# A change to a kernel

A Trainium2 kernel in Tile. Each change is traced through the code before it is run; then its result is given, and at the end why.

## The inputs

From the reference program:

~~~python
D_MODEL = 2048
BATCH = 1
SEQ = 256
DEPTH = 1
A_HEADS = 8
A_HEAD_DIM = 128
A_WIDTH = A_HEADS * A_HEAD_DIM
CHUNK = 128
B_HEADS = 8
B_HEAD_DIM = 128
B_WIDTH = B_HEADS * B_HEAD_DIM
Q_BLOCK = 128
IN_WIDTH = 2 * A_WIDTH + 3 * B_WIDTH + 2 * D_MODEL
N_EXPERTS = 16
N_GROUPS = 4
EXPERTS_PER_GROUP = N_EXPERTS // N_GROUPS
TOP_K = 2
GROUP_SCORE_K = 2
D_EXPERT = 1024
EXPERT_BLOCK = 128
PLE_DIM = 256
ALPHA = (2 * DEPTH) ** 0.25
DEEPNORM_BETA = (8 * DEPTH) ** -0.25
LN_EPS = 1e-5
kernel_name = "hybrid_gmlp_stickbreak_moe_deepnorm"
_drawn_inputs = setup_inputs
def setup_inputs(seed: int = 0) -> dict:
    key = jax.random.key(seed)
    ks = jax.random.split(key, 24)
    def nrm(k, shape, scale):
        return jax.random.normal(k, shape, jnp.float32) * scale
    return {
        "x": nrm(ks[0], (BATCH, SEQ, D_MODEL), 1.0),
        "p": nrm(ks[1], (DEPTH, BATCH, SEQ, PLE_DIM), 1.0),
        "w_in": nrm(ks[2], (DEPTH, D_MODEL, IN_WIDTH), D_MODEL ** -0.5),
        "gmlp_ln_g": 1.0 + nrm(ks[3], (DEPTH, A_WIDTH), 0.02),
        "gmlp_ln_b": nrm(ks[4], (DEPTH, A_WIDTH), 0.02),
        "gmlp_ws": nrm(ks[5], (DEPTH, A_HEADS, CHUNK, CHUNK), CHUNK ** -0.5),
        "gmlp_bs": 1.0 + nrm(ks[6], (DEPTH, A_HEADS, CHUNK), 0.02),
        "w_out_a": nrm(ks[7], (DEPTH, A_WIDTH, D_MODEL), A_WIDTH ** -0.5),
        "w_out_b": nrm(ks[8], (DEPTH, B_WIDTH, D_MODEL), B_WIDTH ** -0.5),
        "w_o": nrm(ks[9], (DEPTH, D_MODEL, D_MODEL), D_MODEL ** -0.5 * DEEPNORM_BETA),
        "ln1_g": 1.0 + nrm(ks[10], (DEPTH, D_MODEL), 0.02),
        "ln1_b": nrm(ks[11], (DEPTH, D_MODEL), 0.02),
        "router_w": nrm(ks[12], (D_MODEL, N_EXPERTS), D_MODEL ** -0.5),
        "router_bias": nrm(ks[13], (N_EXPERTS,), 0.01),
        "exp_w_gate": nrm(ks[14], (DEPTH, N_EXPERTS, D_MODEL, D_EXPERT), D_MODEL ** -0.5),
        "exp_w_up": nrm(ks[15], (DEPTH, N_EXPERTS, D_MODEL, D_EXPERT), D_MODEL ** -0.5),
        "exp_w_down": nrm(ks[16], (DEPTH, N_EXPERTS, D_EXPERT, D_MODEL), D_EXPERT ** -0.5 * DEEPNORM_BETA),
        "ple_w_gate": nrm(ks[17], (DEPTH, D_MODEL, D_MODEL), D_MODEL ** -0.5),
        "ple_w_proj": nrm(ks[18], (DEPTH, PLE_DIM, D_MODEL), PLE_DIM ** -0.5 * DEEPNORM_BETA),
        "ln2_g": 1.0 + nrm(ks[19], (DEPTH, D_MODEL), 0.02),
        "ln2_b": nrm(ks[20], (DEPTH, D_MODEL), 0.02),
    }
def setup_inputs(seed=0):
    import zlib
    import numpy as np
    out = dict(_drawn_inputs(seed))
    spreads = {}
    factors = {'gmlp_ln_g': 15.434, 'gmlp_ln_b': 12.765, 'gmlp_bs': 5.784, 'ln2_g': 8.471, 'ln2_b': 8.358}
    for name, (base, spread) in spreads.items():
        noise = np.random.default_rng([zlib.crc32(name.encode()), seed]).standard_normal(out[name].shape)
        drawn = base * np.exp(spread * noise) if base else spread * noise
        out[name] = jnp.asarray(drawn.astype(out[name].dtype))
    for name, factor in factors.items():
        out[name] = (out[name] * factor).astype(out[name].dtype)
    return out
~~~

## The kernel

This version passes the check below. Parts that the changes do not touch are left out, as marked.

~~~python
from collections import deque
from contextlib import ExitStack
import concourse.bass as bass
import concourse.tile as tile
from concourse import mybir
from concourse._compat import with_exitstack
F32 = mybir.dt.float32
F32R = mybir.dt.float32r
I32 = mybir.dt.int32
BF = mybir.dt.bfloat16
AF = mybir.ActivationFunctionType
OP = mybir.AluOpType
AX = mybir.AxisListType
PSUM = bass.MemoryType.PSUM
T = 256
D = 2048
DC = 16
NH = 8
NE = 16
NG = 4
CAP = 64
ALPHA = 2.0 ** 0.25
EPS = 1e-5
SCALE = 128.0 ** -0.5
NB = 12
PLE0 = 6
@with_exitstack
def trunk(ctx, tc, I, out):
    nc = tc.nc
    PE, ACT, DVE, POOL, SP = nc.tensor, nc.scalar, nc.vector, nc.gpsimd, nc.sync
    consts = ctx.enter_context(tc.tile_pool(name="consts", bufs=1))
    big = ctx.enter_context(tc.tile_pool(name="big", bufs=NB))
    tp = ctx.enter_context(tc.tile_pool(name="tp", bufs=5))
    psum = ctx.enter_context(tc.tile_pool(name="psum", bufs=4, space=PSUM))
    ctx.enter_context(tc.manual_schedule())
    live = [0]
    def B(name, dt=F32):
        assert live[0] < NB, name
        live[0] += 1
        return big.tile([128, 4096], dt, name=name, tag="big")
    def free(n=1):
        live[0] -= n
    def S(name, dt=F32):
        return tp.tile([128, 512], dt, name=name, tag="t")
    def MM():
        return psum.tile([128, 512], F32, name="mm", tag="mm")
    def AUX():
        return psum.tile([128, 512], F32, name="aux", tag="aux")
    def C(name, shape, dt=F32):
        return consts.tile(shape, dt, name=name)
    loads = []
    tiles = {}
    state = {"next": 0, "reserve": 0, "ahead": 12}
    def spec(key, parts):
        loads.append((key, parts))
    w_in, w_oa, w_ob, w_o = I["w_in"], I["w_out_a"], I["w_out_b"], I["w_o"]
    def spec_in(kind, i, base):
        spec((kind, i), [(slice(0, 4096), w_in[base + i].rearrange("p c f -> p (c f)"))])
    for i in range(4):
        spec_in("vb", i, 16)
# ... lines 61 to 67 left out
    for i in range(8):
        spec_in("ga", i, 20)
        spec_in("gb", i, 28)
        spec(("ab", i), [(slice(0, 2048), w_oa[i].rearrange("p c f -> p (c f)")),
                         (slice(2048, 4096), w_ob[i].rearrange("p c f -> p (c f)"))])
    for i in range(8):
        spec(("wo", i), [(slice(0, 4096), w_o[i].rearrange("p c f -> p (c f)"))])
    wg, wu, wd = I["exp_w_gate"], I["exp_w_up"], I["exp_w_down"]
    def spec_ple(i):
        spec(("ple", i), [(slice(0, 4096), I["ple_w_gate"][i].rearrange("p c f -> p (c f)"))])
    def gu_src(w, e, i):
        return w[e].rearrange("(c p) f -> p c f", p=128)[:, 4 * i:4 * i + 4, :]
    def d_src(e, i):
        return wd[e].rearrange("(c p) f -> p c f", p=128)[:, 2 * i:2 * i + 2, :]
    def d_cols(e, o, n):
        return wd[e].rearrange("(c p) f -> p c f", p=128)[:, :, o:o + n]
    def spec_exp(e):
        for i in range(4):
            spec(("eg", e, i), [(None, gu_src(wg, e, i), 4)])
            spec(("eu", e, i), [(None, gu_src(wu, e, i), 4)])
        for i in range(4):
            if e < NE - 1:
                spec(("ed", e, i), [(None, d_src(e, i), 2)])
            else:
                n = 256 if i < 3 else 128
                spec(("ed", e, i), [(None, d_cols(e, h * 1024 + i * 256 + o, n), 8, (2 * o // n + h) * 8 * n, n)
                                    for o in range(0, 256, n) for h in range(2)])
    for e in range(NE):
        spec_exp(e)
        if e == PLE0 - 1:
            spec(("wp", 0), [(None, I["ple_w_proj"].rearrange("(c p) d -> p c d", p=128), 2)])
        if 0 <= e - PLE0 < 8:
            spec_ple(e - PLE0)
    def keep(n=1):
        state["reserve"] += n
    def BR(name):
        keep(-1)
        return B(name)
    def load_one():
        key, parts = loads[state["next"]]
        t = B("w")
        for p in parts:
            if p[0] is None:
                d = t if len(p) == 3 else t[:, p[3]:p[3] + 8 * p[4]]
                SP.dma_start(d.rearrange("p (c f) -> p c f", c=p[2]), p[1])
            else:
                SP.dma_start(t[:, p[0]], p[1])
        tiles[key] = t
        state["next"] += 1
        state["out"] = state.get("out", 0) + 1
    def prefetch():
        while (state["next"] < len(loads) and live[0] + state["reserve"] < NB
               and state.get("out", 0) < state["ahead"]):
            load_one()
    def take(key):
        while key not in tiles:
            load_one()
        return tiles.pop(key)
    def done():
        free()
        state["out"] -= 1
        prefetch()
    bg = deque()
    def pop_bg(n=1):
        for _ in range(n):
            if bg:
                f = bg.popleft()
                if f:
                    f()
    def drain():
        while bg:
            bg.popleft()()
    ACT_TABLE = "natural_log_exp_and_others"
# ... lines 141 to 157 left out
    POOL.iota(jp, pattern=[[1, 128]], base=0, channel_multiplier=-1, allow_small_or_imprecise_dtypes=True)
    ident = C("ident", [128, 128])
    DVE.tensor_scalar(ident, jp, 0.0, None, op0=OP.is_equal)
    tail = C("tail", [128, 128])
    DVE.tensor_scalar(tail, jp, 0.0, None, op0=OP.is_le)
    capm = C("capm", [128, 128])
    DVE.tensor_scalar(capm, jp, 0.0, None, op0=OP.is_gt)
    before = C("before", [128, 128], BF)
    DVE.tensor_copy(before, capm)
    DVE.tensor_scalar(capm, capm, 4.0e30, -1.0e30, op0=OP.mult, op1=OP.add)
    ones = C("ones", [128, 128])
# ... lines 169 to 171 left out
    slots = C("slots", [128, 2, 64])
    POOL.iota(slots, pattern=[[0, 2], [1, 64]], base=1, channel_multiplier=0, allow_small_or_imprecise_dtypes=True)
# ... lines 174 to 184 left out
    def xsplit(c):
        s = slice(c * 256, (c + 2) * 256)
        h = xh[:, c:c + 2, :].rearrange("p c t -> p (c t)")
        ACT.activation(h, xr[:, s], AF.Copy)
        DVE.tensor_sub(xl[:, c:c + 2, :].rearrange("p c t -> p (c t)"), xr[:, s], h.bitcast(F32))
# ... lines 190 to 196 left out
    def plan(keys):
        for k in keys:
            for p in range(8):
                psplit["list"].append((k, p))
# ... lines 201 to 219 left out
    LA = 3
    def next_piece():
        while len(pieces) <= LA and psplit["i"] < len(psplit["list"]):
            split_next()
        return pieces.popleft()
# ... lines 225 to 250 left out
    def block(f, ops_h, ops_l):
        ps = MM()
        for p in range(8):
            f(ps, p, ops_h, ops_l, p == 0, p == 7, 2 * p)
        return ps
# ... lines 256 to 263 left out
    hs = {}
# ... lines 265 to 279 left out
        hs[h] = (zs, l)
    def att2(h):
        zs, l = hs[h]
        su = AUX()
        PE.matmul(su[:, 0:256], tail, l[:, 0:256], start=True, stop=False, skip_group_check=True)
        PE.matmul(su[:, 128:256], ones, l[:, 256:384], start=False, stop=True, skip_group_check=True)
        PE.matmul(su[:, 256:384], tail, l[:, 256:384], start=True, stop=True, skip_group_check=True)
        DVE.tensor_sub(zs[:, 0:384], zs[:, 0:384], su[:, 0:384])
        ACT.activation(zs[:, 0:384], zs[:, 0:384], AF.Exp)
    def att3(h):
        a, _ = hs.pop(h)
        o = AUX()
        PE.matmul(o[:, 0:256], vbv[:, 0, 0, h * 128:(h + 1) * 128], a[:, 0:256], start=True, stop=False,
                  skip_group_check=True)
        PE.matmul(o[:, 128:256], vbv[:, 0, 1, h * 128:(h + 1) * 128], a[:, 256:384], start=False, stop=True,
                  skip_group_check=True)
        ACT.activation(obx[:, 0, h, :], o[:, 0:256], AF.Copy)
        DVE.tensor_sub(obx[:, 1, h, :], o[:, 0:256], obx[:, 0, h, :].bitcast(F32))
    def att_bg(h0):
        h1 = h0 + 1
        bg.extend([lambda: att1(h0), lambda: att1(h1), lambda: att2(h0), lambda: att2(h1),
                   lambda: att3(h0), lambda: att3(h1)])
    for i in range(4):
        ps = block(xs_piece, xh, xl)
        DVE.tensor_copy(vbv[:, 0, :, i * 256:(i + 1) * 256], ps.rearrange("p (a f) -> p a f", a=2))
    for i in range(4):
        ps = block(ws_piece, xh, xl)
        ACT.activation(qk[:, 0, 2 * i:2 * i + 2, :].rearrange("p h t -> p (h t)"), ps, AF.Copy, scale=SCALE)
        ps = block(ws_piece, xh, xl)
# ... lines 309 to 312 left out
        ps = block(xs_piece, xh, xl)
# ... lines 314 to 326 left out
    POOL.affine_select(wsT, wsT, pattern=[[0, NH], [1, 128]], compare_op=OP.is_ge, fill=0.0, base=0,
                       channel_multiplier=-1)
# ... lines 329 to 334 left out
    def v_gelu(a, k):
        vv = v[:, a, k * 512:(k + 1) * 512]
        ACT.activation(vv, vv, AF.Gelu_apprx_tanh)
    def v_stats():
        for a in range(2):
            for k in range(2):
                DVE.bn_stats(vst[:, a, k, :], v[:, a, k * 512:(k + 1) * 512])
        for a in range(2):
            DVE.bn_aggr(vmv[:, a, :], vst[:, a, :, :])
        DVE.tensor_scalar(vrs, vmv[:, :, 1], EPS, None, op0=OP.add)
        POOL.tensor_tensor(vrs, vrs, half, op=OP.pow)
    def v_norm(a, k):
        ks = slice(k * 512, (k + 1) * 512)
        vv = v[:, a, ks]
        DVE.tensor_scalar(vv, vv, vmv[:, a, 0:1], vrs[:, a:a + 1], op0=OP.subtract, op1=OP.mult)
        DVE.tensor_mul(vv, vv, lng[:, ks])
        DVE.tensor_add(vv, vv, lnb[:, ks])
    two = [(a, k) for a in range(2) for k in range(2)]
    bg.extend([lambda a=a, k=k: v_gelu(a, k) for a, k in two])
    bg.append(v_stats)
    bg.extend([lambda a=a, k=k: v_norm(a, k) for a, k in two])
    for i in range(4):
        ps = block(ws_piece, xh, xl)
        ACT.activation(uT[:, 2 * i:2 * i + 2, :].rearrange("p h t -> p (h t)"), ps, AF.Gelu_apprx_tanh)
    def gate(h):
        f = AUX()
        for a in range(2):
            PE.matmul(f[:, a * 128:(a + 1) * 128], v[:, a, h * 128:(h + 1) * 128], wsT[:, h, :],
                      start=True, stop=True)
        y = S("y")
        DVE.tensor_tensor(y[:, 0:256].rearrange("p (a t) -> p a t", a=2),
                          f[:, 0:256].rearrange("p (a t) -> p a t", a=2),
                          bsB[:, h:h + 1, :].to_broadcast([128, 2, 128]), op=OP.add)
        DVE.tensor_mul(y[:, 0:256], y[:, 0:256], uT[:, h, :])
        ACT.activation(yax[:, 0, h, :], y[:, 0:256], AF.Copy)
        DVE.tensor_sub(yax[:, 1, h, :], y[:, 0:256], yax[:, 0, h, :].bitcast(F32))
    drain()
    for h in range(NH):
        bg.append(lambda h=h: gate(h))
    mixh = mixl = None
    for i in range(8):
# ... lines 376 to 381 left out
        if i == 0:
            drain()
            free(2)
            mixh = B("mixh", F32R).rearrange("p (c t) -> p c t", c=DC)
            mixl = B("mixl", F32R).rearrange("p (c t) -> p c t", c=DC)
        for k, src in ((0, yax), (1, obx)):
            ps = MM()
            for p in range(4):
                ws_piece(ps, p, src[:, 0], src[:, 1], p == 0, p == 3, 2 * p)
            DVE.tensor_mul(sg[k], sg[k], ps)
        POOL.tensor_add(sg[0], sg[0], sg[1])
        mh = mixh[:, 2 * i:2 * i + 2, :].rearrange("p c t -> p (c t)")
        ml = mixl[:, 2 * i:2 * i + 2, :].rearrange("p c t -> p (c t)")
        ACT.activation(mh, sg[0], AF.Copy)
        DVE.tensor_sub(ml, sg[0], mh.bitcast(F32))
    free(4)
    x1 = B("x1").rearrange("p (a d) -> p a d", a=2)
    SP.dma_start(x1, I["x"].rearrange("(a p) d -> p a d", p=128))
    gc = C("gc", [128, 2, DC])
    SP.dma_start(gc[:, 0, :], I["ln1_gT"])
    SP.dma_start(gc[:, 1, :], I["ln1_bT"])
    rw = S("rw").rearrange("p (c e) -> p c e", c=DC)
    DVE.memset(rw, 0.0)
    SP.dma_start(rw[:, :, 0:NE], I["router_w"])
    rb = C("rb", [128, NE])
    SP.dma_start(rb, I["router_bias"].to_broadcast([128, NE]))
    lst = C("lst", [128, 2, 8, 6])
    lmv = C("lmv", [128, 2, 2])
    lrs = C("lrs", [128, 2])
    lnm = C("lnm", [128, 2])
    for i in range(8):
        ps = block(xs_piece, mixh, mixl)
        xb = x1[:, :, i * 256:(i + 1) * 256]
        DVE.scalar_tensor_tensor(xb, xb, ALPHA, ps.rearrange("p (a f) -> p a f", a=2), op0=OP.mult, op1=OP.add)
        for a in range(2):
            DVE.bn_stats(lst[:, a, i, :], x1[:, a, i * 256:(i + 1) * 256])
    free(3)
    xg0 = B("xg")
    prefetch()
    for a in range(2):
        DVE.bn_aggr(lmv[:, a, :], lst[:, a, :, :])
    DVE.tensor_scalar(lrs, lmv[:, :, 1], EPS, None, op0=OP.add)
    POOL.tensor_tensor(lrs, lrs, half, op=OP.pow)
    def busy(n):
        ps = AUX()
        for _ in range(n):
            PE.matmul(ps, ones_b, ones_b[:, None, :].to_broadcast([128, 4, 128]), start=True, stop=True)
    busy(13)
    def transposed(pr, dst):
        ps = AUX()
        for j in range(2):
            c = 2 * pr + j
            for a in range(2):
                PE.transpose(ps[:, j * T + a * 128:j * T + (a + 1) * 128], x1[:, a, c * 128:(c + 1) * 128], ident)
        c = 2 * pr
        ACT.activation(dst[:, 0, :], ps[:, 0:T], AF.Identity, scale=gc[:, 0, c:c + 1], bias=gc[:, 1, c:c + 1])
        c = 2 * pr + 1
        DVE.tensor_scalar(dst[:, 1, :], ps[:, T:2 * T], gc[:, 0, c:c + 1], gc[:, 1, c:c + 1],
                          op0=OP.mult, op1=OP.add)
    rps = AUX()
    def route_mm(pr, xt):
        for j in range(2):
            c = 2 * pr + j
            g = c % 4
            PE.matmul(rps[32 * g:32 * g + 32, 0:T], rw[:, c, :], xt[:, j, :], start=(c < 4), stop=(c >= 12),
                      skip_group_check=True, tile_position=(0, 32 * g))
    DVE.scalar_tensor_tensor(lnm, lmv[:, :, 0], -1.0, lrs, op0=OP.mult, op1=OP.mult)
    for q in range(4):
        qs = slice(q * 512, (q + 1) * 512)
        DVE.tensor_scalar(x1[:, 0, qs], x1[:, 0, qs], lmv[:, 0, 0:1], lrs[:, 0:1], op0=OP.subtract, op1=OP.mult)
        ACT.activation(x1[:, 1, qs], x1[:, 1, qs], AF.Identity, scale=lrs[:, 1:2], bias=lnm[:, 1:2])
    xts = {}
    for pr in range(8):
        xts[pr] = S("xt").rearrange("p (c t) -> p c t", c=2)
        transposed(pr, xts[pr])
        if pr % 2 == 1 and pr > 1:
            route_mm(pr - 3, xts[pr - 3])
            route_mm(pr - 2, xts[pr - 2])
    route_mm(6, xts[6])
    route_mm(7, xts[7])
    def r3(name, *shape):
        return C(name, [128, *shape])
    lt = S("lt")
    DVE.tensor_copy(lt[:, 0:256], rps[:, 0:256])
    busy(2)
    lg = AUX()
    for a in range(2):
        PE.transpose(lg[:, a * 128:(a + 1) * 128], lt[:, a * 128:(a + 1) * 128], ident)
    busy(16)
    logit = r3("logit", 2, NE)
    DVE.tensor_reduce(logit, lg[:, 0:256].rearrange("p (a g e) -> p a e g", a=2, g=4)[:, :, 0:NE, :], axis=AX.X,
                      op=OP.add)
    aff = r3("aff", 2, NE)
    ACT.activation(aff, logit, AF.Sigmoid)
    sel = r3("sel", 2, NE)
    DVE.tensor_tensor(sel, aff, rb[:, None, :].to_broadcast([128, 2, NE]), op=OP.add)
    sg4 = sel.rearrange("p a (g e) -> p (a g) e", g=NG)
    cmpt = S("cmpt")[:, 0:256].rearrange("p (k a i j) -> p k a i j", k=2, a=8, i=4)
    gt, eq = cmpt[:, 0], cmpt[:, 1]
    sj = sg4[:, :, None, :].to_broadcast([128, 8, 4, 4])
    se = sg4[:, :, :, None].to_broadcast([128, 8, 4, 4])
    pair = r3("pair", 8, 6)
    gs = r3("gs", 2, NG)
    gm = r3("gm", 2)
    gk = r3("gk", 2, NG)
    A = r3("A", 2, NE)
# ... lines 488 to 492 left out
    DVE.tensor_tensor(gt, sj, se, op=OP.is_gt)
    DVE.tensor_reduce(gs.rearrange("p a g -> p (a g)"), pair, axis=AX.X, op=OP.max)
    DVE.tensor_tensor(eq, sj, se, op=OP.is_equal)
    DVE.tensor_reduce(gm, gs, axis=AX.X, op=OP.max)
    DVE.tensor_tensor(eq, eq, low[:, None, :, :].to_broadcast([128, 8, 4, 4]), op=OP.mult)
    DVE.tensor_tensor(gk, gs, gm[:, :, None].to_broadcast([128, 2, NG]), op=OP.is_equal)
    DVE.tensor_tensor(gt, gt, eq, op=OP.add)
    DVE.tensor_tensor(gk, gk, gidx[:, None, :].to_broadcast([128, 2, NG]), op=OP.mult)
    DVE.tensor_reduce(A4, gt, axis=AX.X, op=OP.add)
    DVE.tensor_reduce(gm, gk, axis=AX.X, op=OP.max)
# ... lines 503 to 509 left out
    pos = r3("pos", 2, NE)
# ... lines 511 to 513 left out
    PE.matmul(cnt[:, 0:NE], ones_b, Ab[:, 0, :], start=True, stop=False)
    PE.matmul(cnt[:, 0:NE], ones_b, Ab[:, 1, :], start=False, stop=True)
    wA = r3("wA", 2, NE)
    ws = r3("ws", 2)
    cmax = C("cmax", [128, 1])
    cmi = C("cmi", [128, 1], I32)
    def weights():
        DVE.tensor_mul(wA, aff, A)
        DVE.tensor_reduce(ws, wA, axis=AX.X, op=OP.add)
        DVE.reciprocal(ws, ws)
        DVE.tensor_tensor(wA, wA, ws[:, :, None].to_broadcast([128, 2, NE]), op=OP.mult)
        DVE.tensor_reduce(cmax, cnt[:, 0:NE], axis=AX.X, op=OP.max)
        DVE.tensor_copy(cmi, cmax)
    grp = {}
    back = {}
    long = {}
    def onehot(g, xg):
        P = S("P").rearrange("p (a e s) -> p a e s", a=2, e=4)
        es = slice(4 * g, 4 * g + 4)
        for a in range(2):
            DVE.tensor_tensor(P[:, a], slots[:, 0:1, :].to_broadcast([128, 4, CAP]),
                              pos[:, a, es, None].to_broadcast([128, 4, CAP]), op=OP.is_equal)
        grp[g] = (P.rearrange("p a e s -> p a (e s)"), xg.rearrange("p (c s) -> p c s", c=DC))
    def weighted(e):
        if not long.get("misc"):
            long["misc"] = BR("misc").rearrange("p (i f) -> p i f", i=8)
            long["pT"] = long["misc"][:, 7, :].rearrange("p (c t) -> p c t", c=2)
            SP.dma_start(long["pT"], I["pT"])
        W = long["misc"][:, 2, :].rearrange("p (a e k s) -> p a e k s", a=2, e=2, k=2)
        PT = long["misc"][:, (e // 2) % 2, :]
        ps = AUX()
        for k in range(2):
            for a in range(2):
                DVE.tensor_scalar(W[:, a, k], slots, pos[:, a, e + k:e + k + 1], wA[:, a, e + k:e + k + 1],
                                  op0=OP.is_equal, op1=OP.mult)
                PE.transpose(ps[:, k * T + a * 128:k * T + (a + 1) * 128],
                             W[:, a, k].rearrange("p k s -> p (k s)"), ident)
        ACT.activation(PT, ps, AF.Copy)
        back[e] = PT[:, 0:T]
        back[e + 1] = PT[:, T:2 * T]
    def gather(g, cp):
        P, xg = grp[g]
        ps = AUX()
        for j in range(2):
            c = 2 * cp + j
            for a in range(2):
                PE.matmul(ps[:, j * 256:(j + 1) * 256], x1[:, a, c * 128:(c + 1) * 128], P[:, a, :],
                          start=(a == 0), stop=(a == 1))
        for j in range(2):
            c = 2 * cp + j
            if j == 0:
                ACT.activation(xg[:, c, :], ps[:, 0:256], AF.Identity, scale=gc[:, 0, c:c + 1], bias=gc[:, 1, c:c + 1])
            else:
                DVE.tensor_scalar(xg[:, c, :], ps[:, 256:512], gc[:, 0, c:c + 1], gc[:, 1, c:c + 1],
                                  op0=OP.mult, op1=OP.add)
    def keep_T(pr):
        if pr == 0:
            long["x1T"] = BR("x1T").rearrange("p (c t) -> p c t", c=DC)
        transposed(pr, long["x1T"][:, 2 * pr:2 * pr + 2, :])
    def residual(q, a):
        ps = AUX()
        for j in range(4):
            PE.transpose(ps[:, j * 128:(j + 1) * 128], long["x1T"][:, 4 * q + j, a * 128:(a + 1) * 128], ident)
        xb = long["acc"][:, a, q * 512:(q + 1) * 512]
        DVE.scalar_tensor_tensor(xb, ps, ALPHA, xb, op0=OP.mult, op1=OP.add)
    def ple(i):
# ... lines 580 to 585 left out
        for a in range(2):
            for c in range(2):
                PE.matmul(pw[:, a * 256:(a + 1) * 256], long["pT"][:, c, a * 128:(a + 1) * 128], long["wp"][:, c, cs],
                          start=(c == 0), stop=(c == 1))
        ps = MM()
        for c in range(DC):
            for a in range(2):
                PE.matmul(ps[:, a * 256:(a + 1) * 256], x1T[:, c, a * 128:(a + 1) * 128], w[:, c, :],
                          start=(c == 0 and a == 0), stop=(c == DC - 1), skip_group_check=True)
            if c % 8 == 7:
                pop_bg()
        s = S("s")
        ACT.activation(s, ps, AF.Sigmoid)
        DVE.tensor_mul(s, s, pw)
        POOL.tensor_add(long["acc"][:, :, cs], long["acc"][:, :, cs], s.rearrange("p (a f) -> p a f", a=2))
        done()
        if i == 7:
            free(2)
    def mm_gu(ps, x, w, c):
        for hf in range(2):
            PE.matmul(ps[64 * hf:64 * hf + 64, :], x, w[:, hf * 512:(hf + 1) * 512],
                      start=(c == 0), stop=(c == DC - 1), skip_group_check=True, tile_position=(0, 64 * hf))
    def hidden(pg, pu, late=None):
        s = S("s")
        ACT.activation(s, pg, AF.Sigmoid)
        DVE.tensor_mul(s, s, pg)
        DVE.tensor_mul(s, s, pu)
        while late:
            late.popleft()()
        ps = AUX()
        for j in range(4):
            PE.transpose(ps[:, j * 128:(j + 1) * 128], s[:, j * 128:(j + 1) * 128], ident)
        hT = S("hT")
        DVE.tensor_copy(hT, ps)
        return hT.rearrange("p (j k s) -> p j k s", j=4, k=2)
    def mm_d(py, hT, w, fc):
        for b in range(2):
            for hf in range(2):
                PE.matmul(py[b][64 * hf:64 * hf + 64, :], hT[:, fc % 4, fc // 4, :],
                          w[:, hf * 1024 + b * 512:hf * 1024 + b * 512 + 512],
                          start=(fc == 0), stop=(fc == 7), skip_group_check=True, tile_position=(0, 64 * hf))
    turn = [0]
    def evac(py):
        y = []
        for p in py:
            y.append(long["misc"][:, 3 + turn[0] % 4, :])
            turn[0] += 1
            ACT.activation(y[-1], p, AF.Copy)
        return y
    def combine_unit(y, PT, first, a, b):
        pss = []
        for hf in range(2):
            ps = AUX()
            PE.matmul(ps, PT[64 * hf:64 * hf + 64, a * 128:(a + 1) * 128],
                      y[b][64 * hf:64 * hf + 64, :], start=True, stop=True, tile_position=(64 * hf, 0))
            pss.append(ps)
        for hf in range(2):
            o = hf * 1024 + b * 512
            xb = long["acc"][:, a, o:o + 512]
            if first:
                DVE.tensor_copy(xb, pss[hf])
            else:
                DVE.tensor_add(xb, xb, pss[hf])
    def combine(y, PT, first=False):
        for b in range(2):
            for a in range(2):
                combine_unit(y, PT, first, a, b)
    def gate_up(e, xg):
        pg, pu = MM(), MM()
        for i in range(4):
            for ps, key in ((pg, "eg"), (pu, "eu")):
                w = take((key, e, i)).rearrange("p (c f) -> p c f", c=4)
                for j in range(4):
                    mm_gu(ps, xg[:, 4 * i + j, :], w[:, j, :], 4 * i + j)
                done()
                pop_bg()
        return hidden(pg, pu, late)
    late = deque()
    def expert(e, xg):
        hT = gate_up(e, xg)
        py = [MM(), MM()]
        for i in range(4):
            w = take(("ed", e, i)).rearrange("p (c f) -> p c f", c=2)
            for j in range(2):
                mm_d(py, hT, w[:, j, :], 2 * i + j)
            done()
            pop_bg()
        y = evac(py)
        def scatter():
            if e == 0:
                long["acc"] = BR("acc").rearrange("p (a d) -> p a d", a=2)
            combine(y, back[e], first=(e == 0))
        if e == NE - 2:
            bg.extend([lambda a=a, b=b: combine_unit(y, back[e], False, a, b) for b in range(2) for a in range(2)])
        else:
            late.append(scatter)
    def last_expert(e, xg):
        hT = gate_up(e, xg)
        PT = back[e]
        todo = deque()
        k = 0
        for i, n in ((0, 256), (1, 256), (2, 256), (3, 128), (3, 128)):
            if k < 4:
                w = take(("ed", e, i))
            wb = w[:, (k - i) * 2048:(k - i) * 2048 + 16 * n].rearrange("p (h c f) -> p h c f", h=2, c=8)
            py = MM()
            for fc in range(8):
                for hf in range(2):
                    PE.matmul(py[64 * hf:64 * hf + 64, 0:n], hT[:, fc % 4, fc // 4, :], wb[:, hf, fc, :],
                              start=(fc == 0), stop=(fc == 7), skip_group_check=True, tile_position=(0, 64 * hf))
            y = long["misc"][:, 3 + k % 4, 0:n]
            ACT.activation(y, py[:, 0:n], AF.Copy)
            def scatter(k=k, n=n, y=y, o=i * 256 + (k - i) * 128):
                pss = {}
                for a in range(2):
                    for hf in range(2):
                        ps = pss[a, hf] = AUX()
                        PE.matmul(ps[:, 0:n], PT[64 * hf:64 * hf + 64, a * 128:(a + 1) * 128],
                                  y[64 * hf:64 * hf + 64, :], start=True, stop=True, tile_position=(64 * hf, 0))
                for a in range(2):
                    for hf in range(2):
                        xb = long["acc"][:, a, hf * 1024 + o:hf * 1024 + o + n]
                        DVE.tensor_add(xb, xb, pss[a, hf][:, 0:n])
                        DVE.bn_stats(fst[:, a, 2 * k + hf, :], xb)
            todo.append(scatter)
            if len(todo) > 1:
                todo.popleft()()
            k += 1
        todo.popleft()()
    def overflow():
        most = nc.values_load(cmi[0:1, 0:1], min_val=0, max_val=T)
        with tc.If(most > CAP):
            with tc.For_i(0, NE, 1) as e:
                ce = C("ce", [128, 2, 2])
                one = bass.ds(e, 1)
                for k, src in enumerate((pos, wA)):
                    DVE.tensor_copy(ce[:, k, :, None], src[:, :, one])
                ow = B("ow").rearrange("p (k f) -> p k f", k=4)
                xg = ow[:, 3, :].rearrange("p (c s) -> p c s", c=DC)
                with tc.For_i(1, T // CAP, 1):
                    DVE.tensor_scalar(ce[:, 0, :], ce[:, 0, :], -float(CAP), None, op0=OP.add)
                    P = S("oP")[:, 0:128].rearrange("p (a s) -> p a s", a=2)
                    W = S("oW")[:, 0:256].rearrange("p (a s) -> p a s", a=2)
                    for a in range(2):
                        DVE.tensor_scalar(P[:, a, :], slots[:, 0, :], ce[:, 0, a:a + 1], None, op0=OP.is_equal)
                        DVE.tensor_scalar(W[:, a, :].rearrange("p (k s) -> p k s", k=2), slots, ce[:, 0, a:a + 1],
                                          ce[:, 1, a:a + 1], op0=OP.is_equal, op1=OP.mult)
                    ps = AUX()
                    for a in range(2):
                        PE.transpose(ps[:, a * 128:(a + 1) * 128], W[:, a, :], ident)
                    PT = S("oPT")
                    DVE.tensor_copy(PT[:, 0:T], ps[:, 0:T])
                    for c in range(DC):
                        ps = AUX()
                        for a in range(2):
                            PE.matmul(ps[:, 0:64], x1[:, a, c * 128:(c + 1) * 128], P[:, a, :],
                                      start=(a == 0), stop=(a == 1))
                        DVE.tensor_scalar(xg[:, c, :], ps[:, 0:64], gc[:, 0, c:c + 1], gc[:, 1, c:c + 1],
                                          op0=OP.mult, op1=OP.add)
                    pg, pu = MM(), MM()
                    n = 0
                    for c in range(DC):
                        for p, w in ((pg, wg), (pu, wu)):
                            SP.dma_start(ow[:, n % 3, :], w[one].rearrange("o (c p) f -> p (o c) f", p=128)[:, c, :])
                            mm_gu(p, xg[:, c, :], ow[:, n % 3, :], c)
                            n += 1
                    hT = hidden(pg, pu)
                    py = [MM(), MM()]
                    for fc in range(8):
                        for hf in range(2):
                            SP.dma_start(ow[:, n % 3, :], wd[one].rearrange("o (c p) f -> p (o c) f", p=128)[
                                :, fc, hf * 1024:(hf + 1) * 1024])
                            for b in range(2):
                                PE.matmul(py[b][64 * hf:64 * hf + 64, :], hT[:, fc % 4, fc // 4, :],
                                          ow[:, n % 3, b * 512:(b + 1) * 512], start=(fc == 0), stop=(fc == 7),
                                          skip_group_check=True, tile_position=(0, 64 * hf))
                            n += 1
                    combine(evac(py), PT)
                free()
    fst = C("fst", [128, 2, 10, 6])
    fmv = C("fmv", [128, 2, 2])
    frs = C("frs", [128, 3, 2])
    onehot(0, xg0)
    gather(0, 0)
    gather(0, 1)
    bg.extend([lambda cp=cp: gather(0, cp) for cp in range(2, 7)])
    bg.append(lambda: (gather(0, 7), keep(2), weights()))
    bg.append(None)
    bg.extend([lambda: weighted(0), lambda: weighted(2)])
    gb2 = None
    nxt = {}
    def start(g):
        onehot(g, BR("xg"))
    for e in range(NE):
        g = e // 4
        if e % 4 == 1 and g > 0:
            bg.append(lambda g=g: weighted(4 * g + 2))
        if g < 3:
            if e % 4 == 1:
                bg.append(lambda g=g: start(g + 1))
                bg.extend([lambda cp=cp, g=g: gather(g + 1, cp) for cp in range(3)])
            if e % 4 == 2:
                bg.extend([lambda cp=cp, g=g: gather(g + 1, cp) for cp in range(3, 6)])
            if e % 4 == 3:
                bg.extend([lambda cp=cp, g=g: gather(g + 1, cp) for cp in range(6, 8)])
                bg.append(lambda g=g: weighted(4 * g + 4))
        if e == 4:
            bg.extend([lambda pr=pr: keep_T(pr) for pr in range(8)])
        if e == 5:
            bg.extend([lambda q=q, a=a: residual(q, a) for q in range(4) for a in range(2)])
        if e == NE - 2:
            rows = BR("rows")
            SP.dma_start(rows[0:1, 0:D], I["ln2_g"])
            SP.dma_start(rows[0:1, D:2 * D], I["ln2_b"])
            keep(2)
        if e == NE - 1:
            keep(-1)
            overflow()
            gb2 = BR("gb2").rearrange("p (k d) -> p k d", k=2)
            for k in range(2):
                POOL.partition_broadcast(gb2[:, k, :], rows[0:1, k * D:(k + 1) * D], channels=128)
        P, xg = grp[g]
        xge = xg[:, :, (e % 4) * 64:(e % 4 + 1) * 64]
        if e < NE - 1:
            expert(e, xge)
        else:
            last_expert(e, xge)
        if e in (0, 3, 4, 8, 12):
            keep()
        if e % 4 == 3:
            drain()
            free()
        if 0 <= e - PLE0 < 8:
            ple(e - PLE0)
    for a in range(2):
        DVE.bn_aggr(fmv[:, a, :], fst[:, a, :, :])
    DVE.tensor_scalar(frs[:, 0, :], fmv[:, :, 1], EPS, None, op0=OP.add)
    POOL.tensor_tensor(frs[:, 1, :], frs[:, 0, :], half, op=OP.pow)
    DVE.scalar_tensor_tensor(frs[:, 2, :], fmv[:, :, 0], -1.0, frs[:, 1, :], op0=OP.mult, op1=OP.mult)
    n = 0
    for q in range(4):
        for a in range(2):
            qs = slice(q * 512, (q + 1) * 512)
            xb = long["acc"][:, a, qs]
            ACT.activation(xb, xb, AF.Identity, scale=frs[:, 1, a:a + 1], bias=frs[:, 2, a:a + 1])
            DVE.tensor_mul(xb, xb, gb2[:, 0, qs])
            (POOL if n in (1, 3, 5) else DVE).tensor_add(xb, xb, gb2[:, 1, qs])
            SP.dma_start(out[a * 128:(a + 1) * 128, qs], xb)
            n += 1
def _lay(inputs):
    import numpy as np
    a = {k: np.asarray(v) for k, v in inputs.items()}
    def cols(w, c, n):
        return w.reshape(c, 128, n, 256).transpose(2, 1, 0, 3)
    d = {
        "x": a["x"][0],
        "xT": a["x"][0].reshape(T, DC, 128).transpose(2, 1, 0),
        "pT": a["p"][0, 0].reshape(T, 2, 128).transpose(2, 1, 0),
        "w_in": cols(a["w_in"][0], DC, 36),
        "w_out_a": cols(a["w_out_a"][0], 8, 8),
        "w_out_b": cols(a["w_out_b"][0], 8, 8),
        "w_o": cols(a["w_o"][0], DC, 8),
        "ple_w_gate": cols(a["ple_w_gate"][0], DC, 8),
        "ple_w_proj": a["ple_w_proj"][0],
        "gmlp_ws": a["gmlp_ws"][0].transpose(2, 0, 1),
        "gmlp_bs": a["gmlp_bs"].reshape(1, 1024),
        "gmlp_ln_g": a["gmlp_ln_g"],
        "gmlp_ln_b": a["gmlp_ln_b"],
        "ln1_g": a["ln1_g"],
        "ln1_b": a["ln1_b"],
        "ln1_gT": a["ln1_g"].reshape(DC, 128).T,
        "ln1_bT": a["ln1_b"].reshape(DC, 128).T,
        "ln2_g": a["ln2_g"],
        "ln2_b": a["ln2_b"],
        "router_w": a["router_w"].reshape(DC, 128, NE).transpose(1, 0, 2),
        "router_bias": a["router_bias"].reshape(1, NE),
        "exp_w_gate": a["exp_w_gate"][0],
        "exp_w_up": a["exp_w_up"][0],
        "exp_w_down": a["exp_w_down"][0],
    }
    return {k: np.ascontiguousarray(v) for k, v in d.items()}
def kernel(**inputs):
# ... lines 868 to 872 left out
    I = {k: nc.dram_tensor(f"in_{k}_dram", v.shape, mybir.dt.from_np(v.dtype), kind="ExternalInput").ap()
         for k, v in d.items()}
    out = nc.dram_tensor("out_0_dram", (T, D), F32, kind="ExternalOutput").ap()
# ... lines 876 to 880 left out
~~~

## The check

Each version is built for the chip and then run in the instruction-level simulator with its race detector on. The run must end, and the outputs must be finite and agree with the reference within bounds. A version can fail by a data race, a semaphore race, a deadlock, NaN or inf, wrong values, a read of memory that it has not written, or a refusal by the build. The simulator fills memory that was never written with NaN and refuses most reads of bytes that still belong to an earlier tile. Tile gives a tile its slot at its first write; tiles of one tag take their slots in the order in which the code first writes them, while other ready work may be reordered; a deadlock over slots is found when the kernel is built.

## Change 1, to the kernel above

~~~diff
--- before.py
+++ after.py
@@ -75,6 +75,8 @@
     wg, wu, wd = I["exp_w_gate"], I["exp_w_up"], I["exp_w_down"]
     def spec_ple(i):
         spec(("ple", i), [(slice(0, 4096), I["ple_w_gate"][i].rearrange("p c f -> p (c f)"))])
+    def wv(w, e):
+        return w[e].rearrange("(c p) f -> p c f", p=128)
     def gu_src(w, e, i):
         return w[e].rearrange("(c p) f -> p c f", p=128)[:, 4 * i:4 * i + 4, :]
     def d_src(e, i):
@@ -82,7 +84,10 @@
     def d_cols(e, o, n):
         return wd[e].rearrange("(c p) f -> p c f", p=128)[:, :, o:o + n]
     def spec_exp(e):
-        for i in range(4):
+        for i in range(8 if e == 0 else 0):
+            spec(("gu", e, i), [(None, wv(w, e)[:, 2 * i:2 * i + 2, :], 2, k * 2048, 256)
+                                for k, w in enumerate((wg, wu))])
+        for i in range(4 if e else 0):
             spec(("eg", e, i), [(None, gu_src(wg, e, i), 4)])
             spec(("eu", e, i), [(None, gu_src(wu, e, i), 4)])
         for i in range(4):
@@ -405,6 +410,9 @@
     SP.dma_start(rw[:, :, 0:NE], I["router_w"])
     rb = C("rb", [128, NE])
     SP.dma_start(rb, I["router_bias"].to_broadcast([128, NE]))
+    rwg = S("rwg").rearrange("p (c e) -> p c e", c=DC)
+    rbias = C("rbias", [128, 1])
+    DVE.memset(rbias, 0.0)
     lst = C("lst", [128, 2, 8, 6])
     lmv = C("lmv", [128, 2, 2])
     lrs = C("lrs", [128, 2])
@@ -415,6 +423,8 @@
         DVE.scalar_tensor_tensor(xb, xb, ALPHA, ps.rearrange("p (a f) -> p a f", a=2), op0=OP.mult, op1=OP.add)
         for a in range(2):
             DVE.bn_stats(lst[:, a, i, :], x1[:, a, i * 256:(i + 1) * 256])
+        if i == 4:
+            DVE.tensor_tensor(rwg, rw, gc[:, 0, :, None].to_broadcast([128, DC, 32]), op=OP.mult)
     free(3)
     xg0 = B("xg")
     prefetch()
@@ -426,7 +436,6 @@
         ps = AUX()
         for _ in range(n):
             PE.matmul(ps, ones_b, ones_b[:, None, :].to_broadcast([128, 4, 128]), start=True, stop=True)
-    busy(13)
     def transposed(pr, dst):
         ps = AUX()
         for j in range(2):
@@ -443,17 +452,42 @@
         for j in range(2):
             c = 2 * pr + j
             g = c % 4
-            PE.matmul(rps[32 * g:32 * g + 32, 0:T], rw[:, c, :], xt[:, j, :], start=(c < 4), stop=(c >= 12),
-                      skip_group_check=True, tile_position=(0, 32 * g))
+            PE.matmul(rps[32 * g:32 * g + 32, 0:T], rwg[:, c, :], xt[:, j * T:(j + 1) * T], start=(c < 4),
+                      stop=(c >= 12), skip_group_check=True, tile_position=(0, 32 * g))
     DVE.scalar_tensor_tensor(lnm, lmv[:, :, 0], -1.0, lrs, op0=OP.mult, op1=OP.mult)
-    for q in range(4):
-        qs = slice(q * 512, (q + 1) * 512)
-        DVE.tensor_scalar(x1[:, 0, qs], x1[:, 0, qs], lmv[:, 0, 0:1], lrs[:, 0:1], op0=OP.subtract, op1=OP.mult)
-        ACT.activation(x1[:, 1, qs], x1[:, 1, qs], AF.Identity, scale=lrs[:, 1:2], bias=lnm[:, 1:2])
+    def norm_d(q, a):
+        xb = x1[:, a, q * 512:(q + 1) * 512]
+        DVE.tensor_scalar(xb, xb, lmv[:, a, 0:1], lrs[:, a:a + 1], op0=OP.subtract, op1=OP.mult)
+    def norm_a(q, a):
+        xb = x1[:, a, q * 512:(q + 1) * 512]
+        ACT.activation(xb, xb, AF.Identity, scale=lrs[:, a:a + 1], bias=lnm[:, a:a + 1])
+    rbp = AUX()
+    for c in range(DC):
+        PE.matmul(rbp[0:32, 0:1], rw[:, c, :], gc[:, 1, c:c + 1], start=(c == 0), stop=(c == DC - 1))
+    DVE.tensor_copy(rbias[0:32, :], rbp[0:32, 0:1])
+    busy(10)
+    norm_d(0, 0)
+    norm_a(0, 1)
+    norm_d(1, 0)
+    norm_a(1, 1)
     xts = {}
     for pr in range(8):
-        xts[pr] = S("xt").rearrange("p (c t) -> p c t", c=2)
-        transposed(pr, xts[pr])
+        ps = MM()
+        for j in range(2):
+            c = 2 * pr + j
+            for a in range(2):
+                PE.transpose(ps[:, j * T + a * 128:j * T + (a + 1) * 128], x1[:, a, c * 128:(c + 1) * 128], ident)
+        xts[pr] = S("xt")
+        if pr % 2 == 0:
+            ACT.activation(xts[pr], ps, AF.Copy)
+        else:
+            DVE.tensor_copy(xts[pr], ps)
+        if pr == 1:
+            norm_d(2, 0)
+            norm_a(2, 1)
+        if pr == 3:
+            norm_d(3, 0)
+            norm_d(3, 1)
         if pr % 2 == 1 and pr > 1:
             route_mm(pr - 3, xts[pr - 3])
             route_mm(pr - 2, xts[pr - 2])
@@ -462,7 +496,7 @@
     def r3(name, *shape):
         return C(name, [128, *shape])
     lt = S("lt")
-    DVE.tensor_copy(lt[:, 0:256], rps[:, 0:256])
+    DVE.tensor_scalar(lt[:, 0:256], rps[:, 0:256], rbias, None, op0=OP.add)
     busy(2)
     lg = AUX()
     for a in range(2):
@@ -534,18 +568,23 @@
             DVE.tensor_tensor(P[:, a], slots[:, 0:1, :].to_broadcast([128, 4, CAP]),
                               pos[:, a, es, None].to_broadcast([128, 4, CAP]), op=OP.is_equal)
         grp[g] = (P.rearrange("p a e s -> p a (e s)"), xg.rearrange("p (c s) -> p c s", c=DC))
+    def spread(e):
+        W = S("W").rearrange("p (a e k s) -> p a e k s", a=2, e=2, k=2)
+        for k in range(2):
+            for a in range(2):
+                DVE.tensor_scalar(W[:, a, k], slots, pos[:, a, e + k:e + k + 1], wA[:, a, e + k:e + k + 1],
+                                  op0=OP.is_equal, op1=OP.mult)
+        back[e] = W
     def weighted(e):
         if not long.get("misc"):
             long["misc"] = BR("misc").rearrange("p (i f) -> p i f", i=8)
             long["pT"] = long["misc"][:, 7, :].rearrange("p (c t) -> p c t", c=2)
             SP.dma_start(long["pT"], I["pT"])
-        W = long["misc"][:, 2, :].rearrange("p (a e k s) -> p a e k s", a=2, e=2, k=2)
+        W = back[e]
         PT = long["misc"][:, (e // 2) % 2, :]
         ps = AUX()
         for k in range(2):
             for a in range(2):
-                DVE.tensor_scalar(W[:, a, k], slots, pos[:, a, e + k:e + k + 1], wA[:, a, e + k:e + k + 1],
-                                  op0=OP.is_equal, op1=OP.mult)
                 PE.transpose(ps[:, k * T + a * 128:k * T + (a + 1) * 128],
                              W[:, a, k].rearrange("p k s -> p (k s)"), ident)
         ACT.activation(PT, ps, AF.Copy)
@@ -605,18 +644,24 @@
         for hf in range(2):
             PE.matmul(ps[64 * hf:64 * hf + 64, :], x, w[:, hf * 512:(hf + 1) * 512],
                       start=(c == 0), stop=(c == DC - 1), skip_group_check=True, tile_position=(0, 64 * hf))
-    def hidden(pg, pu, late=None):
+    def hidden(pg, pu, late=None, fill=0):
         s = S("s")
-        ACT.activation(s, pg, AF.Sigmoid)
-        DVE.tensor_mul(s, s, pg)
-        DVE.tensor_mul(s, s, pu)
+        hT = S("hT")
+        ps = AUX()
+        for k in range(2):
+            ks = slice(k * 256, (k + 1) * 256)
+            ACT.activation(s[:, ks], pg[:, ks], AF.Sigmoid)
+            DVE.tensor_mul(s[:, ks], s[:, ks], pg[:, ks])
+            DVE.tensor_mul(s[:, ks], s[:, ks], pu[:, ks])
         while late:
             late.popleft()()
-        ps = AUX()
-        for j in range(4):
-            PE.transpose(ps[:, j * 128:(j + 1) * 128], s[:, j * 128:(j + 1) * 128], ident)
-        hT = S("hT")
-        DVE.tensor_copy(hT, ps)
+        if fill:
+            busy(fill)
+        for k in range(2):
+            for j in range(2 * k, 2 * k + 2):
+                PE.transpose(ps[:, j * 128:(j + 1) * 128], s[:, j * 128:(j + 1) * 128], ident)
+            ks = slice(k * 256, (k + 1) * 256)
+            (DVE.tensor_copy if k else ACT.copy)(hT[:, ks], ps[:, ks])
         return hT.rearrange("p (j k s) -> p j k s", j=4, k=2)
     def mm_d(py, hT, w, fc):
         for b in range(2):
@@ -652,6 +697,15 @@
                 combine_unit(y, PT, first, a, b)
     def gate_up(e, xg):
         pg, pu = MM(), MM()
+        for i in range(8 if e == 0 else 0):
+            w = take(("gu", e, i)).rearrange("p (k c f) -> p k c f", k=2, c=2)
+            for k, ps in enumerate((pg, pu)):
+                for j in range(2):
+                    mm_gu(ps, xg[:, 2 * i + j, :], w[:, k, j, :], 2 * i + j)
+            done()
+            pop_bg()
+        if e == 0:
+            return hidden(pg, pu, fill=6)
         for i in range(4):
             for ps, key in ((pg, "eg"), (pu, "eu")):
                 w = take((key, e, i)).rearrange("p (c f) -> p c f", c=4)
@@ -676,12 +730,13 @@
                 long["acc"] = BR("acc").rearrange("p (a d) -> p a d", a=2)
             combine(y, back[e], first=(e == 0))
         if e == NE - 2:
+            bg.append(lambda: last_slots(NE - 1))
             bg.extend([lambda a=a, b=b: combine_unit(y, back[e], False, a, b) for b in range(2) for a in range(2)])
         else:
             late.append(scatter)
     def last_expert(e, xg):
         hT = gate_up(e, xg)
-        PT = back[e]
+        PT, PO = back[e], back["PO"]
         todo = deque()
         k = 0
         for i, n in ((0, 256), (1, 256), (2, 256), (3, 128), (3, 128)):
@@ -693,25 +748,60 @@
                 for hf in range(2):
                     PE.matmul(py[64 * hf:64 * hf + 64, 0:n], hT[:, fc % 4, fc // 4, :], wb[:, hf, fc, :],
                               start=(fc == 0), stop=(fc == 7), skip_group_check=True, tile_position=(0, 64 * hf))
-            y = long["misc"][:, 3 + k % 4, 0:n]
-            ACT.activation(y, py[:, 0:n], AF.Copy)
+            yt = S("ys", F32R)
+            y = [yt[:, 0:n], yt[:, 256:256 + n]]
+            if n == 256:
+                ACT.activation(y[0], py[:, 0:n], AF.Copy, scale=wcol)
+                DVE.scalar_tensor_tensor(y[1], py[:, 0:n], wcol, y[0].bitcast(F32), op0=OP.mult, op1=OP.subtract)
+            else:
+                y = long["misc"][:, k, 0:n]
+                ACT.activation(y, py[:, 0:n], AF.Copy)
             def scatter(k=k, n=n, y=y, o=i * 256 + (k - i) * 128):
                 pss = {}
                 for a in range(2):
                     for hf in range(2):
                         ps = pss[a, hf] = AUX()
-                        PE.matmul(ps[:, 0:n], PT[64 * hf:64 * hf + 64, a * 128:(a + 1) * 128],
-                                  y[64 * hf:64 * hf + 64, :], start=True, stop=True, tile_position=(64 * hf, 0))
+                        hs, ts = slice(64 * hf, 64 * hf + 64), slice(a * 128, (a + 1) * 128)
+                        if n == 256:
+                            for j in range(2):
+                                PE.matmul(ps[:, 0:n], PO[hs, ts], y[j][hs, :], start=(j == 0), stop=(j == 1),
+                                          tile_position=(64 * hf, 0))
+                        else:
+                            PE.matmul(ps[:, 0:n], PT[hs, ts], y[hs, :], start=True, stop=True,
+                                      tile_position=(64 * hf, 0))
+                cut = []
                 for a in range(2):
                     for hf in range(2):
-                        xb = long["acc"][:, a, hf * 1024 + o:hf * 1024 + o + n]
+                        o2 = hf * 1024 + o
+                        xb = long["acc"][:, a, o2:o2 + n]
                         DVE.tensor_add(xb, xb, pss[a, hf][:, 0:n])
                         DVE.bn_stats(fst[:, a, 2 * k + hf, :], xb)
+                        cut.append((xb, gb2[:, 0, o2:o2 + n]))
+                return cut
             todo.append(scatter)
             if len(todo) > 1:
-                todo.popleft()()
+                gain(todo.popleft()())
             k += 1
-        todo.popleft()()
+        return todo.popleft()()
+    def gain(cut):
+        for xb, g in cut:
+            DVE.tensor_mul(xb, xb, g)
+    wcol = C("wcol", [128, 1])
+    def last_slots(e):
+        W = S("W").rearrange("p (o a k s) -> p o a k s", o=2, a=2, k=2)
+        for a in range(2):
+            DVE.tensor_scalar(W[:, 0, a], slots, pos[:, a, e:e + 1], wA[:, a, e:e + 1], op0=OP.is_equal, op1=OP.mult)
+            DVE.tensor_scalar(W[:, 1, a], slots, pos[:, a, e:e + 1], None, op0=OP.is_equal)
+        W = W.rearrange("p o a k s -> p o a (k s)")
+        ps = AUX()
+        for a in range(2):
+            PE.matmul(ps[:, 0:1], W[:, 0, a], ones[:, 0:1], start=(a == 0), stop=(a == 1))
+        DVE.tensor_copy(wcol, ps[:, 0:1])
+        ps = AUX()
+        for a in range(2):
+            PE.transpose(ps[:, a * 128:(a + 1) * 128], W[:, 1, a], ident)
+        back["PO"] = S("PO", F32R)
+        ACT.activation(back["PO"][:, 0:T], ps[:, 0:T], AF.Copy)
     def overflow():
         most = nc.values_load(cmi[0:1, 0:1], min_val=0, max_val=T)
         with tc.If(most > CAP):
@@ -765,21 +855,24 @@
     fst = C("fst", [128, 2, 10, 6])
     fmv = C("fmv", [128, 2, 2])
     frs = C("frs", [128, 3, 2])
+    pair2 = C("pair2", [128, 2, 2])
+    DVE.memset(pair2, 1.0)
     onehot(0, xg0)
     gather(0, 0)
     gather(0, 1)
+    weights()
+    spread(0)
     bg.extend([lambda cp=cp: gather(0, cp) for cp in range(2, 7)])
-    bg.append(lambda: (gather(0, 7), keep(2), weights()))
-    bg.append(None)
-    bg.extend([lambda: weighted(0), lambda: weighted(2)])
-    gb2 = None
+    bg.append(lambda: (gather(0, 7), keep(2)))
+    bg.extend([lambda: spread(2), lambda: weighted(0), lambda: weighted(2)])
+    gb2 = cut = rows = None
     nxt = {}
     def start(g):
         onehot(g, BR("xg"))
     for e in range(NE):
         g = e // 4
         if e % 4 == 1 and g > 0:
-            bg.append(lambda g=g: weighted(4 * g + 2))
+            bg.extend([lambda g=g: spread(4 * g + 2), None, lambda g=g: weighted(4 * g + 2)])
         if g < 3:
             if e % 4 == 1:
                 bg.append(lambda g=g: start(g + 1))
@@ -788,7 +881,7 @@
                 bg.extend([lambda cp=cp, g=g: gather(g + 1, cp) for cp in range(3, 6)])
             if e % 4 == 3:
                 bg.extend([lambda cp=cp, g=g: gather(g + 1, cp) for cp in range(6, 8)])
-                bg.append(lambda g=g: weighted(4 * g + 4))
+                bg.extend([lambda g=g: spread(4 * g + 4), None, lambda g=g: weighted(4 * g + 4)])
         if e == 4:
             bg.extend([lambda pr=pr: keep_T(pr) for pr in range(8)])
         if e == 5:
@@ -797,6 +890,7 @@
             rows = BR("rows")
             SP.dma_start(rows[0:1, 0:D], I["ln2_g"])
             SP.dma_start(rows[0:1, D:2 * D], I["ln2_b"])
+            SP.dma_start(rows[1:2, 0:D], I["ln2_b"])
             keep(2)
         if e == NE - 1:
             keep(-1)
@@ -809,7 +903,7 @@
         if e < NE - 1:
             expert(e, xge)
         else:
-            last_expert(e, xge)
+            cut = last_expert(e, xge)
         if e in (0, 3, 4, 8, 12):
             keep()
         if e % 4 == 3:
@@ -821,17 +915,39 @@
         DVE.bn_aggr(fmv[:, a, :], fst[:, a, :, :])
     DVE.tensor_scalar(frs[:, 0, :], fmv[:, :, 1], EPS, None, op0=OP.add)
     POOL.tensor_tensor(frs[:, 1, :], frs[:, 0, :], half, op=OP.pow)
-    DVE.scalar_tensor_tensor(frs[:, 2, :], fmv[:, :, 0], -1.0, frs[:, 1, :], op0=OP.mult, op1=OP.mult)
-    n = 0
-    for q in range(4):
-        for a in range(2):
-            qs = slice(q * 512, (q + 1) * 512)
-            xb = long["acc"][:, a, qs]
-            ACT.activation(xb, xb, AF.Identity, scale=frs[:, 1, a:a + 1], bias=frs[:, 2, a:a + 1])
-            DVE.tensor_mul(xb, xb, gb2[:, 0, qs])
-            (POOL if n in (1, 3, 5) else DVE).tensor_add(xb, xb, gb2[:, 1, qs])
-            SP.dma_start(out[a * 128:(a + 1) * 128, qs], xb)
-            n += 1
+    gain(cut)
+    nm = frs[:, 2, :]
+    DVE.scalar_tensor_tensor(nm, fmv[:, :, 0], -1.0, frs[:, 1, :], op0=OP.mult, op1=OP.mult)
+    for a in range(2):
+        DVE.tensor_copy(pair2[:, a, 0:1], nm[:, a:a + 1])
+    ps = AUX()
+    for a in range(2):
+        PE.transpose(ps[0:2, a * 128:(a + 1) * 128], pair2[:, a, :], ident)
+    lh = S("lh")
+    ACT.activation(lh[0:2, 0:T], ps[0:2, 0:T], AF.Copy)
+    units = [(q, a) for q in range(4) for a in range(2)]
+    pcs = {}
+    for n, (q, a) in enumerate(units):
+        if n < 2:
+            continue
+        pcs[n] = MM() if n % 2 else AUX()
+        PE.matmul(pcs[n], lh[0:2, a * 128:(a + 1) * 128], rows[0:2, q * 512:(q + 1) * 512], start=True, stop=True)
+    for n, (q, a) in enumerate(units):
+        qs = slice(q * 512, (q + 1) * 512)
+        xb = long["acc"][:, a, qs]
+        if n < 2:
+            c = S("c")
+            DVE.scalar_tensor_tensor(c, gb2[:, 0, qs], nm[:, a:a + 1], gb2[:, 1, qs], op0=OP.mult, op1=OP.add)
+        else:
+            c = pcs[n]
+        if n in (3, 5):
+            t = S("t")
+            ACT.activation(xb, xb, AF.Copy, scale=frs[:, 1, a:a + 1])
+            ACT.activation(t, c, AF.Copy)
+            POOL.tensor_add(xb, xb, t)
+        else:
+            DVE.scalar_tensor_tensor(xb, xb, frs[:, 1, a:a + 1], c, op0=OP.mult, op1=OP.add)
+        SP.dma_start(out[a * 128:(a + 1) * 128, qs], xb)
 def _lay(inputs):
     import numpy as np
     a = {k: np.asarray(v) for k, v in inputs.items()}
~~~

### Trace

1. Hunks in order.
- `wv`, `spec_exp`: expert 0 gets eight `("gu", 0, i)` loads, two DMAs each, instead of eg/eu.
- `rwg` (tag `t`), `rbias` (consts), the `i == 4` multiply.
- Router: `rwg` in `route_mm`, `rbp` (aux), `norm_d`/`norm_a`, transposes moved to tag `mm`, bias added into `lt`.
- `spread`/`weighted`: W moves from `misc[:, 2]` to tag `t`.
- `hidden`: halves and `fill`. `gate_up`: "gu" path.
- `last_expert`: `ys` hi/lo, `PO`, `wcol`, `gain`. `last_slots` is new.
- `pair2`, bg order, third `rows` DMA, new epilogue.

2. "gu" layout. Each part has length 5, so `d = t[:, p[3]:p[3] + 8 * p[4]]`: columns 0:2048 for k=0 and 2048:4096 for k=1, viewed as c=2, f=1024. The source `[:, 2i:2i+2, :]` is [128,2,1024]. The reader splits `(k c f)` with k=2, c=2. For i=0, c is 0,1; i=4 gives 8,9; i=7 gives 14,15. Start falls on c=0 and stop on 15. Eight tiles replace eight, with one `done()` each, so the live count is unchanged.

3. Router algebra. `rwg` is rw times gain, and xt now holds only the normalized value. `rbp[0:32, 0:1]` sums rw[:, c, :]ᵀ · b over 16 chunks. `rbias` is 0 on partitions 32 to 127 by memset, and the later reduction over g adds quadrant 0's bias exactly once. rw is zeroed before its DMA, so columns 16 to 31 are finite. The values agree with the old affine.

4. Is each x1 piece normalized before its transpose? pr 0 to 3 reads columns 0 to 1023, covered by the four norms before the loop. pr=1 issues q2 for both halves, ahead of pr=4,5 (columns 1024 to 1535). pr=3 issues q3 for both, ahead of pr=6,7. All eight (q,a) pairs occur once. `lnm` is written before the first `norm_a`.

5. Slots of tag `t`, five. rw and rwg, then xt0, xt1, xt2 fill five. xt3 needs one: rw's last reader is the `rbp` loop, already issued. xt4 and xt5 take xt0 and xt1, freed by `route_mm` at pr=3; xt6 and xt7 follow pr=5. `rwg` lives to `route_mm(7)`, harmless. A fixed rotation would put xt4 on a live router weight, but slots come from a free pool, and rw in the old code lived the same way.

6. Can rwg, written at i=4, starve the split pieces in blocks 5 to 7? `split_next` and `xs_piece` are partly left out, so the pieces' tag is not visible. Should each take one `t` slot, three remain beside rw and rwg. A fourth split would then wait for the oldest piece's matmul, which is ready work on PE and does not need that split. No cycle follows from the printed lines, though this stays the least visible place.

7. W between `spread` and `weighted`. Expert 0: `spread(0)` runs after `weights()`, which writes wA. Pops in `gate_up(0)`: gathers 2 to 6 are pops 1-5, gather 7 with `keep(2)` is 6, `spread(2)` is 7, `weighted(0)` is 8; its `BR("misc")` follows `keep(2)`. `weighted(2)` falls in the down loop. P ends at pop 6, leaving W0, W2, s, hT: four slots at most. `back[e]` is W and then PT; `scatter` reads it one expert later, after `weighted`.

8. `drain` calls `bg.popleft()()` and would fail on a None. Counts: e=3 queues 2+3=5 against 12 pops. e=5 queues 3+4+8=15, leaving 3 for e=6, where 3 more make 6. e=7, e=11 queue 5 each. e=15 holds last_slots plus four units against eight pops. No None reaches a drain.

9. `hidden` halves: `ACT.copy` reads ps columns 0:256 while PE may transpose into 256:512 of one bank. The Trainium skill's PSUM page says two engines on one bank and quadrant collide, reads included. This is a Tile kernel with one PSUM tile, and Tile orders same-bank pairs of two engines within a tensor; the ACT/DVE reads of pg fall under it too. ps is obtained before `late`, but its slot comes at the first transpose. Sigmoid of half k precedes its multiply in dependency order.

10. `overflow` uses oP, oW, oPT, s, hT: five at worst, with none live outside, since PO and the last W come from bg afterwards. `turn` is 30, so evac uses misc 5 and 6, clear of expert 14's pending y in 3 and 4.

11. `last_slots`: W[:,0,a] holds weight times one-hot over (k s), both halves. Matmul with `ones[:, 0:1]` gives wcol for all 128 rows. It is the first pop of `gate_up(15)`, so wcol and `back["PO"]` exist before use. y0 is the rounded weighted output and y1 its remainder; one-hot PO recovers their sum. Operands are F32R on both sides, written by ACT or DVE as F32R. The stt has one PSUM input. For n=128 the unweighted y with weighted PT is kept; k=3,4 land in misc 3,4, whose readers were the earlier units. The unused `ys` there has no first write, hence no slot. Live: PO, hT, two ys.

12. `rows` is now read to the end. It stays counted in `live` (no free matches it), so no later load counts on its slot. Row 1 columns 0:2048 are filled by the third DMA; the matmuls read only `rows[0:2, q*512...]`, at most 2048.

13. Epilogue. pair2 is (nm, 1); the transpose puts nm on partition 0 and 1 on partition 1 of lh. K=2 product gives nm·g+b. acc is multiplied by g once per cut, after `bn_stats`: four gains inside, the returned cut in `gain(cut)`. gb2 is broadcast before `last_expert`. Then xb·rstd + c is the LayerNorm. aux: transpose plus n=2,4,6; mm: n=3,5,7. POOL adds only SBUF t; ACT moves the PSUM c first.

14. Operand check: AF.Copy with a per-partition scale is new; the ScalarE page allows a `[128,1]` pointer scale. F32R with K=64 at row 64 is also new; two row tiles write separate AUX banks, as the PSUM page asks. consts grows by three tiny tiles; the full sum cannot be formed.

15. No fault emerged. The riskiest new access is the epilogue's read of `rows[1:2]`, closed by `SP.dma_start(rows[1:2, 0:D], I["ln2_b"])`. Remaining doubt is the slot pressure of step 6 and the builder's view of the new operands. The forecast is a pass.

Verdict before the run: it passes the check (chance of passing: 77 in 100).

### Result

The version passed the check.

## Why change 1 passed

A near version deadlocked:

~~~text
DeadlockException: Deadlock detected!
Tile oP_10047 (needed by I-10017, BassTileConditionalBlock from kernel.py::806) is waiting for a slot of tag 't' of pool 'tp' (bufs=5); only 1 of that tag's slots is held (by W_9626), but this control-flow block can't start until as many are free as its body uses.
If the tiles on a line above must be live at the same time, raise bufs= for their tag or give some of them another tag.
  line 991, in kernel: with tile.TileContext(nc) as tc:
~~~

From that version to this one:

~~~diff
--- before.py
+++ after.py
@@ -589,5 +589,4 @@
                              W[:, a, k].rearrange("p k s -> p (k s)"), ident)
         ACT.activation(PT, ps, AF.Copy)
-        back[e, "W"] = W
         back[e] = PT[:, 0:T]
         back[e + 1] = PT[:, T:2 * T]
@@ -790,14 +789,16 @@
     wcol = C("wcol", [128, 1])
     def last_slots(e):
-        W = back[e - 1, "W"]
+        W = S("W").rearrange("p (o a k s) -> p o a k s", o=2, a=2, k=2)
+        for a in range(2):
+            DVE.tensor_scalar(W[:, 0, a], slots, pos[:, a, e:e + 1], wA[:, a, e:e + 1], op0=OP.is_equal, op1=OP.mult)
+            DVE.tensor_scalar(W[:, 1, a], slots, pos[:, a, e:e + 1], None, op0=OP.is_equal)
+        W = W.rearrange("p o a k s -> p o a (k s)")
         ps = AUX()
         for a in range(2):
-            PE.matmul(ps[:, 0:1], W[:, a, 1].rearrange("p k s -> p (k s)"), ones[:, 0:1], start=(a == 0), stop=(a == 1))
+            PE.matmul(ps[:, 0:1], W[:, 0, a], ones[:, 0:1], start=(a == 0), stop=(a == 1))
         DVE.tensor_copy(wcol, ps[:, 0:1])
-        for a in range(2):
-            DVE.tensor_scalar(W[:, a, 1], slots, pos[:, a, e:e + 1], None, op0=OP.is_equal)
         ps = AUX()
         for a in range(2):
-            PE.transpose(ps[:, a * 128:(a + 1) * 128], W[:, a, 1].rearrange("p k s -> p (k s)"), ident)
+            PE.transpose(ps[:, a * 128:(a + 1) * 128], W[:, 1, a], ident)
         back["PO"] = S("PO", F32R)
         ACT.activation(back["PO"][:, 0:T], ps[:, 0:T], AF.Copy)
~~~

The new tail needs expert 15's slot weights and one-hot in a `t` tile, while `overflow()` sits just before that expert. Its body names five `t` tiles: `oP`, `oW`, `oPT`, and `s` and `hT` from `hidden`. The pool has `bufs=5`. The rule comes from the message: a control-flow block cannot start until as many slots are free as its body uses. One tile live across the block therefore blocks it.

The near version kept `back[e, "W"] = W` in `weighted`, and `last_slots` read it through `W = back[e - 1, "W"]`. That W, written by `spread(14)` during expert 13, still had readers after the conditional block. The message says as much: one slot held, by `W_9626`, with `oP_10047` waiting.

The passing line is `W = S("W").rearrange("p (o a k s) -> p o a k s", o=2, a=2, k=2)` inside `last_slots`. `bg.append(lambda: last_slots(NE - 1))` follows expert 14's own pops, so it first runs at the first pop of `gate_up(15)`, after `overflow()`. W and `PO` get their slots there, and `spread(14)`'s W ends with `weighted(14)`. The failure was at build time, so nothing reached a chip.

The trace in hindsight. The forecast was right. Step 10 decided it: "five at worst, with none live outside, since PO and the last W come from bg afterwards". Its five names recount against `bufs=5`, and step 11's "first pop" holds because nothing is queued ahead of it by then. Step 10 did not state that the block needs the slots free at its start; that comes from the message. Step 15 named `rows[1:2]` as riskiest, and the near run shows the slot held across the block was a real risk.

Step 6 rested on left-out lines (`split_next`, `xs_piece`); the pass settles that `rwg` there causes no deadlock. It also settles step 15's doubt about the builder's view of the new operands that step 14 lists.

To carry over. When a change reads a pooled tile after a Tile conditional block, count the tiles of that tag in the block's body: if a tile that the body does not use is live across the block, and body tiles plus such tiles exceed `bufs`, the block cannot start. Check whether the tile's first write falls after the block.
